# Synchronisation of the shared-expert row loads with the final x1 stores in a hybrid conv/attention/MoE kernel

A Trainium2 kernel in raw Bass, reviewed for correctness before it was run.

## The reference

~~~python
import math
import jax, jax.numpy as jnp
from jax import lax
import numpy as np
D_MODEL = 1024
BATCH = 1
SEQ = 1024
DEPTH = 1
EPS = 1e-6
D_CONV = D_MODEL // 2
CONV_K = 3
HEAD_DIM = 64
N_HEADS = (D_MODEL // 2) // HEAD_DIM
N_KV_HEADS = 2
GQA_GROUP = N_HEADS // N_KV_HEADS
D_ATTN = N_HEADS * HEAD_DIM
D_KV = N_KV_HEADS * HEAD_DIM
WINDOW = 128
BLK = 128
D_MIX = D_CONV + D_ATTN
D_IN_PROJ = 3 * D_CONV + D_ATTN + 2 * D_KV
N_EXPERTS = 64
TOP_K = 8
N_GROUPS = 8
TOPK_GROUPS = 4
D_EXPERT = D_MODEL // 4
ROUTED_SCALE = 2.5
MOE_BLK = 128
kernel_name = "hymba_conv_swa_sink_alibi_moe_block"
def _alibi_slopes(n_heads):
    return np.array([2.0 ** (-8.0 * (h + 1) / n_heads) for h in range(n_heads)], dtype=np.float32)
def rms_norm(x, w):
    xf = x.astype(jnp.float32)
    y = xf * lax.rsqrt(jnp.mean(xf * xf, axis=-1, keepdims=True) + EPS)
    return (y * w.astype(jnp.float32)).astype(x.dtype)
def short_conv_mixer(b_gate, c_gate, h, conv_w):
    S = h.shape[1]
    u = c_gate * h
    u_pad = jnp.pad(u, ((0, 0), (CONV_K - 1, 0), (0, 0)))
    v = conv_w[0] * u_pad[:, 0:S]
    for k in range(1, CONV_K):
        v = v + conv_w[k] * u_pad[:, k:k + S]
    return b_gate * v
def sliding_window_attention(q, k, v, sinks):
    Bsz, S = q.shape[0], q.shape[1]
    nb = S // BLK
    qb = q.reshape(Bsz, nb, BLK, N_KV_HEADS, GQA_GROUP, HEAD_DIM)
    kb = k.reshape(Bsz, nb, BLK, N_KV_HEADS, HEAD_DIM)
    vb = v.reshape(Bsz, nb, BLK, N_KV_HEADS, HEAD_DIM)
    pad = ((0, 0), (1, 0), (0, 0), (0, 0), (0, 0))
    kk = jnp.concatenate([jnp.pad(kb, pad)[:, :-1], kb], axis=2)
    vv = jnp.concatenate([jnp.pad(vb, pad)[:, :-1], vb], axis=2)
    s = jnp.einsum('bnqhgd,bnkhd->bhgnqk', qb, kk,
                   preferred_element_type=jnp.float32) * (HEAD_DIM ** -0.5)
    qi = jnp.arange(BLK)[:, None]
    kj = jnp.arange(2 * BLK)[None, :]
    dist = qi - kj + BLK
    key_pos = jnp.arange(nb)[:, None, None] * BLK - BLK + kj[None]
    mask = (dist >= 0)[None] & (dist < WINDOW)[None] & (key_pos >= 0)
    slopes = jnp.asarray(_alibi_slopes(N_HEADS)).reshape(N_KV_HEADS, GQA_GROUP)
    bias = -slopes[:, :, None, None, None] * dist.astype(jnp.float32)[None, None, None]
    s = jnp.where(mask, s + bias, -jnp.inf)
    sink = jnp.broadcast_to(
        sinks.astype(jnp.float32).reshape(1, N_KV_HEADS, GQA_GROUP, 1, 1, 1),
        s.shape[:-1] + (1,))
    p = jax.nn.softmax(jnp.concatenate([s, sink], axis=-1), axis=-1)[..., :-1]
    o = jnp.einsum('bhgnqk,bnkhd->bnqhgd', p.astype(vv.dtype), vv)
    return o.reshape(Bsz, S, N_HEADS * HEAD_DIM)
def swiglu(x, w_gate, w_up, w_down):
    return (jax.nn.silu(x @ w_gate) * (x @ w_up)) @ w_down
def moe_ffn(xf, w_router, router_bias, w_eg, w_eu, w_ed, w_sg, w_su, w_sd):
    N, D = xf.shape
    scores = jax.nn.sigmoid(xf.astype(jnp.float32) @ w_router.astype(jnp.float32))
    biased = scores + router_bias.astype(jnp.float32)
    grp = biased.reshape(N, N_GROUPS, N_EXPERTS // N_GROUPS)
    grp_score = lax.top_k(grp, 2)[0].sum(-1)
    _, top_groups = lax.top_k(grp_score, TOPK_GROUPS)
    group_mask = jax.nn.one_hot(top_groups, N_GROUPS, dtype=jnp.float32).sum(1) > 0
    expert_mask = jnp.repeat(group_mask, N_EXPERTS // N_GROUPS, axis=1)
    _, top_idx = lax.top_k(jnp.where(expert_mask, biased, -jnp.inf), TOP_K)
    top_w = jnp.take_along_axis(scores, top_idx, axis=1)
    top_w = top_w / jnp.sum(top_w, axis=-1, keepdims=True) * ROUTED_SCALE
    A = N * TOP_K
    flat_e = top_idx.reshape(-1)
    flat_tok = jnp.repeat(jnp.arange(N, dtype=jnp.int32), TOP_K)
    flat_w = top_w.reshape(-1)
    order = jnp.argsort(flat_e)
    sorted_e = flat_e[order]
    counts = jnp.bincount(flat_e, length=N_EXPERTS)
    starts = jnp.cumsum(counts) - counts
    padded = (counts + MOE_BLK - 1) // MOE_BLK * MOE_BLK
    pad_end = jnp.cumsum(padded)
    pad_start = pad_end - padded
    dest = pad_start[sorted_e] + (jnp.arange(A) - starts[sorted_e])
    n_blocks = -(-A // MOE_BLK) + N_EXPERTS
    P = n_blocks * MOE_BLK
    buf_tok = jnp.full((P,), N, dtype=jnp.int32).at[dest].set(flat_tok[order])
    buf_w = jnp.zeros((P,), jnp.float32).at[dest].set(flat_w[order])
    block_e = jnp.clip(jnp.searchsorted(pad_end, jnp.arange(n_blocks) * MOE_BLK, side='right'),
                       0, N_EXPERTS - 1)
    x_pad = jnp.concatenate([xf, jnp.zeros((1, D), xf.dtype)], axis=0)
    def expert_block(args):
        tok, e = args
        xb = x_pad[tok]
        return swiglu(xb, w_eg[e], w_eu[e], w_ed[e])
    y = lax.map(expert_block, (buf_tok.reshape(n_blocks, MOE_BLK), block_e)).reshape(P, D)
    y = y * buf_w[:, None].astype(y.dtype)
    routed = jnp.zeros((N + 1, D), y.dtype).at[buf_tok].add(y)[:N]
    return routed + swiglu(xf, w_sg, w_su, w_sd)
def setup_inputs(seed: int = 0) -> dict:
    key = jax.random.key(seed)
    ks = jax.random.split(key, 20)
    f32 = jnp.float32
    nrm = lambda k, shape, scale: jax.random.normal(k, shape, f32) * scale
    gain = lambda k, shape: 1.0 + 0.02 * jax.random.normal(k, shape, f32)
    L = DEPTH
    return {
        "x": jax.random.normal(ks[0], (BATCH, SEQ, D_MODEL), f32),
        "mix_norm_w": gain(ks[1], (L, D_MODEL)),
        "w_in": nrm(ks[2], (L, D_MODEL, D_IN_PROJ), D_MODEL ** -0.5),
        "conv_w": nrm(ks[3], (L, CONV_K, D_CONV), CONV_K ** -0.5),
        "q_norm_w": gain(ks[4], (L, HEAD_DIM)),
        "k_norm_w": gain(ks[5], (L, HEAD_DIM)),
        "sinks": nrm(ks[6], (L, N_HEADS), 0.5),
        "conv_out_norm_w": gain(ks[7], (L, D_CONV)),
        "attn_out_norm_w": gain(ks[8], (L, D_ATTN)),
        "w_out": nrm(ks[9], (L, D_MIX, D_MODEL), D_MIX ** -0.5),
        "ffn_norm_w": gain(ks[10], (L, D_MODEL)),
        "w_router": nrm(ks[11], (L, D_MODEL, N_EXPERTS), D_MODEL ** -0.5),
        "router_bias": nrm(ks[12], (L, N_EXPERTS), 0.01),
        "w_exp_gate": nrm(ks[13], (L, N_EXPERTS, D_MODEL, D_EXPERT), D_MODEL ** -0.5),
        "w_exp_up": nrm(ks[14], (L, N_EXPERTS, D_MODEL, D_EXPERT), D_MODEL ** -0.5),
        "w_exp_down": nrm(ks[15], (L, N_EXPERTS, D_EXPERT, D_MODEL), D_EXPERT ** -0.5),
        "w_sh_gate": nrm(ks[16], (L, D_MODEL, D_EXPERT), D_MODEL ** -0.5),
        "w_sh_up": nrm(ks[17], (L, D_MODEL, D_EXPERT), D_MODEL ** -0.5),
        "w_sh_down": nrm(ks[18], (L, D_EXPERT, D_MODEL), D_EXPERT ** -0.5),
    }
def reference(x, mix_norm_w, w_in, conv_w, q_norm_w, k_norm_w, sinks, conv_out_norm_w,
              attn_out_norm_w, w_out, ffn_norm_w, w_router, router_bias, w_exp_gate,
              w_exp_up, w_exp_down, w_sh_gate, w_sh_up, w_sh_down):
    Bsz, S, D = x.shape
    for l in range(DEPTH):
        u = rms_norm(x, mix_norm_w[l])
        proj = u @ w_in[l]
        b_gate, c_gate, h, q, k, v = jnp.split(
            proj, np.cumsum([D_CONV, D_CONV, D_CONV, D_ATTN, D_KV]).tolist(), axis=-1)
        y_conv = short_conv_mixer(b_gate, c_gate, h, conv_w[l])
        q = rms_norm(q.reshape(Bsz, S, N_HEADS, HEAD_DIM), q_norm_w[l])
        k = rms_norm(k.reshape(Bsz, S, N_KV_HEADS, HEAD_DIM), k_norm_w[l])
        v = v.reshape(Bsz, S, N_KV_HEADS, HEAD_DIM)
        y_attn = sliding_window_attention(q, k, v, sinks[l])
        y_mix = jnp.concatenate([rms_norm(y_conv, conv_out_norm_w[l]),
                                 rms_norm(y_attn, attn_out_norm_w[l])], axis=-1)
        x = x + y_mix @ w_out[l]
        xn = rms_norm(x, ffn_norm_w[l]).reshape(Bsz * S, D)
        x = x + moe_ffn(xn, w_router[l], router_bias[l], w_exp_gate[l], w_exp_up[l],
                        w_exp_down[l], w_sh_gate[l], w_sh_up[l], w_sh_down[l]).reshape(Bsz, S, D)
    return x
_drawn_inputs = setup_inputs
def setup_inputs(seed=0):
    import zlib
    import numpy as np
    out = dict(_drawn_inputs(seed))
    spreads = {}
    factors = {}
    for name, (base, spread) in spreads.items():
        noise = np.random.default_rng([zlib.crc32(name.encode()), seed]).standard_normal(out[name].shape)
        drawn = base * np.exp(spread * noise) if base else spread * noise
        out[name] = __import__('jax').numpy.asarray(drawn.astype(out[name].dtype))
    for name, factor in factors.items():
        out[name] = (out[name] * factor).astype(out[name].dtype)
    return out
~~~

## The kernel before

This version failed with a data race:

~~~text
RaceCondition: Single-core race (core 0)
WRITE(area) without proper synchronization with prior op READ(area) that updates x1_st to 112, but this WRITE only waited on x1_st >= 96. Both are SDMA packets (numbered per (queue, engine) ring, over the whole run, in the order their producers registered them): prior is packets on SWDGE queue 0 (qPoolDynamic) engines 0,1,2,3,4,5,6,7,8,9,10,11,12,13,14,15 (#65 on engine 0); current is packets on HWDGE queue of SP (qSPDynamicHW) engines 0,1,2,3,4,5,6,7,8,9,10,11,12,13,14,15 (#50 on engine 0): different DMA queues, and nothing but a waited semaphore orders packets across queues. Remedy: wait the [cut]
Prior Instruction I-570 :  PL DMACopy out=[dt.float32@x1_dram_set+786432:[[1024, 128], [1, 1024]]] in=[dt.float32@area_set+1024:[[14336, 128], [1, 1024]]] queue=qPoolDynamic mode=Copy oob_is_err=True cce_op=AluOpType.bypass single_packet=False ant_dge_precooked=False  update:S[x1_st]+=16
Current Instruction I-141 :  SP DMACopy out=[dt.float32@area_set+1024:[[14336, 128], [1, 1024]]] in=[dt.float32@xn_dram_set+131072:[[1024, 128], [1, 1024]]] queue=qSPDynamicHW mode=Copy oob_is_err=True cce_op=AluOpType.bypass single_packet=False ant_dge_precooked=True  update:S[r_ld1]+=16
~~~

Parts that the change does not touch are left out, as marked.

~~~python
from contextlib import ExitStack
import concourse.bass as bass
from concourse import mybir
F32 = mybir.dt.float32
BF16 = mybir.dt.bfloat16
I32 = mybir.dt.int32
ALU = mybir.AluOpType
ACT = mybir.ActivationFunctionType
AX = mybir.AxisListType
P = 128
EPS = 1e-6
BIG = 1e30
SCALE_ROUTED = 2.5
class Tile:
    def __init__(self, t):
        self.t, self.par, self.buf, self.use = t, t % 2, (t + 1) % 3, t // 3 + 1
        self.rows = slice(t * P, (t + 1) * P)
def hymba_moe(nc, x, mix_norm_w, w_in, conv_w, q_norm_w, k_norm_w, sinks, conv_out_norm_w, attn_out_norm_w,
              w_out, ffn_norm_w, w_router, router_bias, w_exp_gate, w_exp_up, w_exp_down, w_sh_gate, w_sh_up,
              w_sh_down, out):
    S, D = x.shape[1], x.shape[2]
    DC = conv_w.shape[2]
    HD = q_norm_w.shape[1]
    NH = sinks.shape[1]
    DA = NH * HD
    DIN = w_in.shape[2]
    DKV = (DIN - 3 * DC - DA) // 2
    NKV = DKV // HD
    HP = NH // NKV
    NE = w_router.shape[2]
    FE = w_exp_gate.shape[3]
    NG, TOPG, TOPK = 8, 4, 8
    EG = NE // NG
    NT = S // P
    KT = D // P
    FT = FE // P
    assert NT == 8 and KT == 8 and NKV == 2 and DC == DA == 512 and FT == 2
    HB = P // 2
    JMAX = S * TOPK // P + NE // 2
    JT = JMAX + 6
    MIN_JOBS = S * TOPK // P
    NSLOT = 4
    NSH = NT
    SLOTW = 3 * KT * FE
    x2, out2 = x[0], out[0]
    mixw_d, convw_d = mix_norm_w[0], conv_w[0]
    with ExitStack() as ctx:
        def sb(name, shape, dt=F32):
            return ctx.enter_context(nc.sbuf_tensor(name, shape, dt))
        def sem(name):
            return ctx.enter_context(nc.semaphore(name))
        u_dram = nc.dram_tensor("u_dram", [S + 2, DC], F32).ap()
        xn_dram = nc.dram_tensor("xn_dram", [S, D], F32).ap()
        x1_dram = nc.dram_tensor("x1_dram", [S, D], F32).ap()
        table = nc.dram_tensor("slot_table", [NE * S, 2], F32).ap()
        psP = ctx.enter_context(nc.psum_tensor("psP", [P, 2, 512], F32))
        psT = ctx.enter_context(nc.psum_tensor("psT", [P, 8, 128], F32))
        psW = ctx.enter_context(nc.psum_tensor("psW", [P, 4, 512], F32))
        WIN = KT * DIN
# ... lines 60 to 82 left out
        AREA = 14 * 1024
# ... lines 84 to 128 left out
        wsum = sb("wsum", [P, 2])
        w_all = sb("w_all", [P, NT, NE])
        m_all = sb("m_all", [P, NT, NE], BF16)
        msum = sb("msum", [P, NT + 1, NE], BF16)
        addr = mr
        tops = sb("tops", [P, 8])
# ... lines 135 to 144 left out
        gu1_at = at[0]
        cut(2 * D)
        xT = [cut(D).rearrange("p (k n) -> p k n", k=KT),
              bias[:, 0:NH // 2, :].rearrange("p h (a n) -> p (h a) n", n=P)]
        sg, hh = kv_sb[:, 0, :], kv_sb[:, 1, :]
        hT = cut(FE).rearrange("p (f n) -> p f n", f=FT)
        base = cut(2 * NE)
        tab_i = cut(JT).bitcast(I32)
        tab_w = cut(JT)
        GUW = KT * FE
        up1 = at[0] - gu1_at
        assert up1 >= GUW
        gu1 = area[:, gu1_at:gu1_at + 2 * up1].rearrange("p (m n) -> p m n", m=2)[:, :, 0:GUW]
        cut(GUW - (at[0] - gu1_at - up1))
        gu0 = cut(2 * GUW).rearrange("p (m n) -> p m n", m=2)
        gu_b = [gu0.rearrange("p m (k f) -> p m k f", k=KT), gu1.rearrange("p m (k f) -> p m k f", k=KT)]
        tabB_i = cut(JT)[0:HB, :].bitcast(I32)
        dn_b = wts[:, NSLOT * SLOTW:NSLOT * SLOTW + FT * D]
        cnt_i = sb("cnt_i", [NE, 2], I32)
        nb_row = sb("nb_row", [NE, P], BF16)
        jend_col = sb("jend_col", [NE, 1])
        ended = sb("ended", [NE, 2 * JT], BF16)
        ring_i = sb("ring_i", [P, JT + 1], I32)
        ringB_i = sb("ringB_i", [P, JT], I32)
        jend_f = bi.bitcast(I32)
        jend_i = sb("jend_i", [P, NE], I32)
        n_jobs = sb("n_jobs", [P, 10], I32)
        slot_i = sb("slot_i", [P, NT * 8], I32)
        pay = sb("pay", [P, NT, 8, 2])
        tok_i = sb("tok_i", [P, NT, 8], I32)
        gidx = sb("gidx", [P, 2], I32)
        sidx = [sb(f"sidx{b}", [HB, 2], I32) for b in range(2)]
        s_const_ld = sem("const_ld")
        s_mixw_ld = sem("mixw_ld")
        s_const_pool = sem("const_pool")
        s_const_dve = sem("const_dve")
        s_wout_ld = sem("wout_ld")
        s_init_st = sem("init_st")
        s_u_st = sem("u_st")
        s_u_ld = sem("u_ld")
        s_xn_st = sem("xn_st")
        s_x1_st = sem("x1_st")
        s_x_rms = sem("x_rms")
        s_uT_ready = sem("uT_ready")
        s_tx = sem("tx")
        s_txn = sem("txn")
        s_tqk = sem("tqk")
        s_ty = sem("ty")
        s_scores = sem("scores")
        s_pt = sem("pt")
        s_pv = sem("pv")
        s_proj = sem("proj")
        s_proj_out = sem("proj_out")
        s_logits = sem("logits")
        s_position = sem("position")
        s_outproj = sem("outproj")
        s_qk_norm = sem("qk_norm")
        s_qkT = sem("qkT")
        s_soft = sem("soft")
        s_exps = sem("exps")
        s_pT_ready = sem("pT_ready")
        s_o_norm = sem("o_norm")
        s_yc_sq = sem("yc_sq")
        s_ya_sq = sem("ya_sq")
        s_yc_rms = sem("yc_rms")
        s_ya_rms = sem("ya_rms")
        s_yc_scaled = sem("yc_scaled")
        s_ya_scaled = sem("ya_scaled")
        s_yT_ready = sem("yT_ready")
        s_u_ready = sem("u_ready")
        s_conv = sem("conv")
        s_x1_ready = sem("x1_ready")
        s_x1_sq = sem("x1_sq")
        s_xn_ready = sem("xn_ready")
        s_xnT_ready = sem("xnT_ready")
        s_sigm = sem("sigm")
        s_route = sem("route")
        s_pos_ready = sem("pos_ready")
        s_pre_pe = sem("pre_pe")
        s_post = sem("post")
        s_post_pe = sem("post_pe")
        s_n_jobs = sem("n_jobs_ready")
        s_slots = sem("slots")
        s_jobrow_pe = sem("jobrow_pe")
        s_jobrow = sem("jobrow_ready")
        s_tab_t = sem("tab_t")
        s_tab = sem("tab")
        s_sc_tab = sem("sc_tab")
        s_xg_t = sem("xg_t")
        s_gu = sem("gu")
        s_silu = sem("silu")
        s_h_ready = sem("h_ready")
        s_th = sem("th")
        s_hT_ready = sem("hT_ready")
        s_down = sem("down")
        s_y_ready = sem("y_ready")
        s_xT_ready = sem("xT_ready")
        s_idx_cp = sem("idx_cp")
        s_added = [sem("added_out"), sem("added_x1")]
        s_merged = sem("merged")
        s_jobs_ld = sem("jobs_ld")
        s_gu_copy = sem("gu_copy")
        s_dn_copy = sem("dn_copy")
        s_x_sq = sem("x_sq")
        x_ld = [sem(f"x_ld{b}") for b in range(3)]
        g_ld = [sem(f"g_ld{b}") for b in range(2)]
        r_ld = [sem(f"r_ld{b}") for b in range(2)]
        sh_st = [sem(f"sh_st{b}") for b in range(2)]
        win_ld = [sem(f"win_ld_{g}") for g in ("c", "h", "b", "q", "kv")]
        gu_ld = [sem(f"gu_ld{b}") for b in range(NSLOT)]
        dn_ld = [sem(f"dn_ld{b}") for b in range(NSLOT)]
        carried = {e.engine: sem(f"carried_{n}") for n, e in
                   (("sp", nc.sync), ("pool", nc.gpsimd), ("dve", nc.vector))}
        N_CONST = 11
        GROUPS = [("c", DC, DC), ("h", 2 * DC, DC), ("b", 0, DC), ("q", 3 * DC, DA), ("kv", 3 * DC + DA, 2 * DKV)]
        NGR = len(GROUPS)
        N_RT = NG + 17
        N_SL = 5
        CD = 13
        J_TAB = 3
        tiles = [Tile(t) for t in range(NT)]
        def front(step):
            for T in tiles:
                N = tiles[T.t + 1] if T.t + 1 < NT else None
                NN = tiles[T.t + 2] if T.t + 2 < NT else None
                step(T, N, NN, tiles[T.t - 1] if T.t else None)
        def routed_jobs(eng, c, jobs):
            pairs = eng.value_load(n_jobs[0:1, 2 + c:3 + c], min_val=MIN_JOBS // 2 - c, max_val=JMAX // 2)
            full = eng.value_load(n_jobs[0:1, 4 + c:5 + c], min_val=MIN_JOBS // 4 - c, max_val=JMAX // 4)
            with eng.Fori(0, full) as i:
                jobs(i * 2, (0, 1))
                jobs(i * 2 + 1, (0, 1))
            two = eng.alloc_register(f"two_{c}")
            eng.reg_load(two, n_jobs[0:1, 6 + c:7 + c])
            with eng.If_ne(two, 0):
                jobs(full * 2, (0, 1))
            one = eng.alloc_register(f"one_{c}")
            eng.reg_load(one, n_jobs[0:1, 8 + c:9 + c])
            with eng.If_ne(one, 0):
                jobs(pairs, (0,))
            return one
        def carry(eng):
            eng.sem_inc(carried[eng.engine], 1)
        def bc(ap, shape):
            return ap.to_broadcast(shape)
        block = ctx.enter_context(nc.Block())
        @block.sync
        def _(sp):
            def load_x(T):
                sp.dma_start(x_sb[:, T.buf], x2[T.rows, :]).then_inc(x_ld[T.buf], 16)
            load_x(tiles[0])
            for g, (_, c0, n) in enumerate(GROUPS):
                sp.dma_start(w_in_sb[:, :, c0:c0 + n], w_in[0].rearrange("(k p) n -> p k n", p=P)[:, :, c0:c0 + n]) \
                  .then_inc(win_ld[g], 16)
                if g == 2:
                    sp.wait_ge(s_const_pool, 15)
            load_x(tiles[1])
            sp.dma_start(w_out_sb, w_out[0].rearrange("(k p) n -> p k n", p=P)).then_inc(s_wout_ld, 16)
            load_x(tiles[2])
            sp.wait_ge(s_const_dve, 5)
            sp.dma_start(table.rearrange("(p q j) c -> p q (j c)", p=P, q=NE * S // (P * P)),
                         bc(tabT[:, 0:P, :].rearrange("p j c -> p (j c)").unsqueeze(1), [P, NE * S // (P * P), 2 * P])) \
              .then_inc(s_init_st, 16)
            sp.dma_start(u_dram[0:2, :], zrow[:, :]).then_inc(s_init_st, 16)
            sp.wait_ge(s_init_st, 32)
            def shift_u(T):
                sp.wait_ge(s_u_ready, T.t + 1)
                sp.dma_start(u_dram[T.t * P + 2:(T.t + 1) * P + 2, :], u_sb).then_inc(s_u_st, 16)
                sp.wait_ge(s_u_st, (T.t + 1) * 16)
                if T.t:
                    sp.wait_ge(s_conv, T.t * 6)
                sp.dma_start(u1, u_dram[T.t * P + 1:(T.t + 1) * P + 1, :]).then_inc(s_u_ld, 16)
                sp.dma_start(u2, u_dram[T.t * P:(T.t + 1) * P, :]).then_inc(s_u_ld, 16)
            shift_u(tiles[0])
            def step(T, N, NN, B):
                if B and NN:
                    sp.wait_ge(s_x1_st, T.t * 16)
                    sp.wait_ge(s_xn_ready, T.t * 3)
                    load_x(NN)
                if N:
                    shift_u(N)
            front(step)
            def load_gu(slot, gate, up):
                w = wts[:, slot * SLOTW:slot * SLOTW + 2 * GUW]
                sp.dma_start(w[:, 0:GUW], gate.rearrange("(p k) f -> p (k f)", k=KT)).then_inc(gu_ld[slot], 16)
                sp.dma_start(w[:, GUW:2 * GUW], up.rearrange("(p k) f -> p (k f)", k=KT)).then_inc(gu_ld[slot], 16)
            def load_dn(slot, down):
                w = wts[:, slot * SLOTW + 2 * GUW:(slot + 1) * SLOTW]
                sp.dma_start(w, down.rearrange("(p k) f -> p (k f)", k=FT)).then_inc(dn_ld[slot], 16)
            def load_w(slot, gate, up, down):
                load_gu(slot, gate, up)
                load_dn(slot, down)
            sp.wait_ge(s_proj, NT * NGR)
            load_w(0, w_sh_gate[0], w_sh_up[0], w_sh_down[0])
            load_w(1, w_exp_gate[0, 0], w_exp_up[0, 0], w_exp_down[0, 0])
            load_w(2, w_exp_gate[0, 1], w_exp_up[0, 1], w_exp_down[0, 1])
            def shared_rows(j, par):
                sp.dma_start(xg[:, par], xn_dram[bass.ds(j * P, P), :]).then_inc(r_ld[par], 16)
            sp.wait_ge(s_x1_ready, NT)
            sp.wait_ge(s_xn_st, 16 * (NT - 1))
            shared_rows(0, 0)
            shared_rows(1, 1)
            sp.wait_ge(s_xn_st, 16 * NT)
            sp.wait_ge(s_x1_st, 16 * NT)
            sp.wait_ge(s_pv, NT)
            load_w(3, w_exp_gate[0, 2], w_exp_up[0, 2], w_exp_down[0, 2])
            def shared_out(j, par):
                sp.wait_ge(s_y_ready, j + 1)
                sp.dma_start(out2[bass.ds(j * P, P), :], ysb[:, par]).then_inc(sh_st[par], 16)
            for j in range(NSH):
                if j + 2 < NSH:
                    sp.wait_ge(s_xg_t, j + 1)
                    shared_rows(j + 2, j % 2)
                if j >= 1:
                    shared_out(j - 1, (j - 1) % 2)
            def expert(w, e):
                return w[0, bass.ds(e, 1)].rearrange("a k f -> (a k) f")
            sp.wait_ge(s_down, NSH)
            load_w(0, w_exp_gate[0, 3], w_exp_up[0, 3], w_exp_down[0, 3])
            shared_out(NSH - 1, (NSH - 1) % 2)
            sp.wait_ge(s_n_jobs, 4)
            with sp.Fori(0, (NE - NSLOT) // NSLOT) as i:
                for k in range(NSLOT):
                    e = i * NSLOT + NSLOT + k
                    slot = (k + 1) % NSLOT
                    ended_at = sp.value_load(jend_i[0:1, bass.ds(e - NSLOT, 1)], min_val=0, max_val=JMAX)
                    sp.wait_ge(s_gu, ended_at + NSH)
                    load_gu(slot, expert(w_exp_gate, e), expert(w_exp_up, e))
                    sp.wait_ge(s_down, ended_at + NSH)
                    load_dn(slot, expert(w_exp_down, e))
            n = sp.value_load(n_jobs[0:1, 0:1], min_val=MIN_JOBS, max_val=JMAX)
            for b in range(2):
                sp.wait_ge(s_added[b], n * 16)
            sp.wait_ge(s_merged, 8 * S // P)
            carry(sp)
        @block.gpsimd
        def _(pool):
            def const(dst, src):
                pool.dma_start(dst, src, allow_slow_non_contiguous=True).then_inc(s_const_ld, 16)
            pool.dma_start(mixw[:, :], mix_norm_w[0].rearrange("(k p) -> p k", p=P),
                           allow_slow_non_contiguous=True).then_inc(s_mixw_ld, 16)
            nc.gpsimd.memset(minus_half[:, :], -0.5).then_inc(s_const_pool, 1)
            nc.gpsimd.memset(ident[:, :], 0.0).then_inc(s_const_pool, 1)
            pool.wait_ge(s_const_pool, 2)
            nc.gpsimd.affine_select(out=ident[:, :], in_=ident[:, :], compare_op=ALU.not_equal, fill=1.0, base=0,
                                    pattern=[[-1, P]], channel_multiplier=1).then_inc(s_const_pool, 1)
            def rsqrt(out_, in_, n, sem_, before):
                pool.wait_ge(sem_, before)
                nc.gpsimd.tensor_tensor(out_, in_, minus_half[:, 0:n], ALU.pow).then_inc(sem_, 1)
            def rsqrt_x(T):
                rsqrt(st_x[:, 2:3], st_x[:, 1:2], 1, s_x_rms, T.t * 2 + 1)
            rsqrt_x(tiles[0])
            const(outw[:, 0:KT // 2], conv_out_norm_w[0].rearrange("(k p) -> p k", p=P))
            const(outw[:, KT // 2:KT], attn_out_norm_w[0].rearrange("(k p) -> p k", p=P))
            for h in range(NKV):
                const(qw[h * HD:(h + 1) * HD, :], q_norm_w[0].rearrange("(p a) -> p a", a=1))
                const(kw[h * HD:(h + 1) * HD, :], k_norm_w[0].rearrange("(p a) -> p a", a=1))
            const(sink[:, :], sinks[0].partition_broadcast(P))
            const(convw[:, :, :].rearrange("p k n -> p (k n)"), conv_w[0].rearrange("k n -> (k n)").partition_broadcast(P))
            const(ffnw[:, :], ffn_norm_w[0].partition_broadcast(P))
            const(rbias[:, :], router_bias[0].partition_broadcast(P))
            const(wr[:, :, :].rearrange("p k n -> p (k n)"), w_router[0].rearrange("(p k) n -> p (k n)", k=KT))
            nc.gpsimd.memset(ones_bf[:, :], 1.0).then_inc(s_const_pool, 1)
            nc.gpsimd.memset(tri_bf[:, :], 1.0).then_inc(s_const_pool, 1)
            nc.gpsimd.memset(upper_bf[:, :], 1.0).then_inc(s_const_pool, 1)
            nc.gpsimd.memset(gtri[:, :, :], 1.0).then_inc(s_const_pool, 1)
            pool.wait_ge(s_const_pool, 7)
            nc.gpsimd.affine_select(out=tri_bf[:, :], in_=tri_bf[:, :], compare_op=ALU.is_gt, fill=0.0, base=0,
                                    pattern=[[1, P]], channel_multiplier=-1).then_inc(s_const_pool, 1)
            nc.gpsimd.affine_select(out=upper_bf[:, 0:NE], in_=upper_bf[:, 0:NE], compare_op=ALU.is_gt, fill=0.0,
                                    base=0, pattern=[[1, NE]], channel_multiplier=-1).then_inc(s_const_pool, 1)
            nc.gpsimd.affine_select(out=upper_bf[:, NE:2 * NE], in_=upper_bf[:, NE:2 * NE], compare_op=ALU.is_ge,
                                    fill=0.0, base=0, pattern=[[1, NE]], channel_multiplier=-1) \
                .then_inc(s_const_pool, 1)
            nc.gpsimd.affine_select(out=gtri[:, :, :], in_=gtri[:, :, :], compare_op=ALU.is_gt, fill=0.0, base=0,
                                    pattern=[[1, NG], [-1, NG]], channel_multiplier=0).then_inc(s_const_pool, 1)
            nc.gpsimd.iota(dist_i, pattern=[[-P, 2], [-1, P]], base=P, channel_multiplier=1) \
                .then_inc(s_const_pool, 1)
            nc.gpsimd.iota(iota_ji, pattern=[[1, 2], [2, JT]], base=0, channel_multiplier=0).then_inc(s_const_pool, 1)
            nc.gpsimd.iota(eo_i, pattern=[[S, NE]], base=0, channel_multiplier=0).then_inc(s_const_pool, 1)
            nc.gpsimd.iota(tok_i[:, :, :], pattern=[[P, NT], [0, 8]], base=0, channel_multiplier=1) \
                .then_inc(s_const_pool, 1)
            def store(T):
                pool.wait_ge(s_xn_ready, (T.t + 1) * 3)
                pool.dma_start(xn_dram[T.rows, :], xn).then_inc(s_xn_st, 16)
                pool.dma_start(x1_dram[T.rows, :], x_sb[:, T.buf]).then_inc(s_x1_st, 16)
            def rsqrt_qk(T):
                rsqrt(st_q[:, 2, :], st_q[:, 1, :], NH + NKV, s_qk_norm, T.t * 8 + 5)
            def rsqrt_yc(T):
                rsqrt(st_y[:, 2, 0:1], st_y[:, 1, 0:1], 1, s_yc_rms, T.t * 2 + 1)
            def rsqrt_ya(T):
                rsqrt(st_y[:, 2, 1:2], st_y[:, 1, 1:2], 1, s_ya_rms, T.t * 2 + 1)
            def rsqrt_xn(T):
                rsqrt(st_n[:, 2:3], st_n[:, 1:2], 1, s_xn_ready, T.t * 3 + 1)
            def scatter_slots(t):
                if t == 0:
                    pool.wait_ge(s_init_st, 32)
                pool.wait_ge(s_slots, N_SL * (t + 1))
                for j in range(8):
                    n = t * 8 + j
                    pool.indirect_dma_start(out=table[:, :],
                                            out_offset=bass.IndirectOffsetOnAxis(ap=slot_i[:, n:n + 1], axis=0),
                                            in_=pay[:, t, j, :], in_offset=None).then_inc(s_sc_tab, 16)
            rsqrt_qk(tiles[0])
            rsqrt_x(tiles[1])
            rsqrt_yc(tiles[0])
            def step(T, N, NN, B):
                if B:
                    rsqrt_xn(B)
                    store(B)
                if T.t >= 2:
                    scatter_slots(T.t - 2)
                rsqrt_ya(T)
                if N:
                    rsqrt_qk(N)
                if NN:
                    rsqrt_x(NN)
                if N:
                    rsqrt_yc(N)
            front(step)
            rsqrt_xn(tiles[-1])
            store(tiles[-1])
            scatter_slots(NT - 2)
            scatter_slots(NT - 1)
            pool.wait_ge(s_sc_tab, 16 * NT * 8)
            pool.wait_ge(s_jobrow, 4)
            for b in range(2):
                pool.indirect_dma_start(out=tabT[0:JMAX, b * HB:(b + 1) * HB, :].rearrange("p j c -> p (j c)"),
                                        out_offset=None, in_=table.rearrange("(r j) c -> r (j c)", j=HB),
                                        in_offset=bass.IndirectOffsetOnAxis(ap=jobrow_i[:, b:b + 1], axis=0),
                                        bounds_check=NE * S // HB - 1, oob_is_err=False).then_inc(s_jobs_ld, 16)
            def gather(j, par, copies):
                pool.wait_ge(s_xg_t, j - 1)
                nc.gpsimd.tensor_copy(gidx[:, par:par + 1], tab_i[:, bass.ds(j - NSH, 1)]).then_inc(s_idx_cp, 1)
                pool.wait_ge(s_idx_cp, copies + 1)
                carry(pool)
                pool.indirect_dma_start(out=xg[:, par], out_offset=None, in_=xn_dram[:, :],
                                        in_offset=bass.IndirectOffsetOnAxis(ap=gidx[:, par:par + 1], axis=0),
                                        bounds_check=S - 1, oob_is_err=False).then_inc(g_ld[par], 16)
            def scatter(j, par, copies):
                nc.gpsimd.tensor_copy(sidx[0][:, par:par + 1], tab_i[0:HB, bass.ds(j - NSH, 1)]).then_inc(s_idx_cp, 1)
                nc.gpsimd.tensor_copy(sidx[1][:, par:par + 1], tabB_i[:, bass.ds(j - NSH, 1)]).then_inc(s_idx_cp, 1)
                pool.wait_ge(s_idx_cp, copies + 2)
                pool.wait_ge(s_y_ready, j + 1)
                for b in range(2):
                    r = slice(b * HB, (b + 1) * HB)
                    pool.wait_ge(s_added[b], (j - NSH) * 16)
                    carry(pool)
                    pool.indirect_dma_start(out=(out2, x1_dram)[b][:, :],
                                            out_offset=bass.IndirectOffsetOnAxis(ap=sidx[b][:, par:par + 1], axis=0),
                                            in_=ysb[r, par], in_offset=None, bounds_check=S - 1,
                                            oob_is_err=False, compute_op=ALU.add).then_inc(s_added[b], 16)
            pool.wait_ge(s_tab, 3)
            gather(NSH, 0, 0)
            gather(NSH + 1, 1, 1)
            gather(NSH + 2, 0, 2)
            gather(NSH + 3, 1, 3)
            pool.wait_ge(s_x1_st, 16 * NT)
            for b in range(2):
                pool.wait_ge(sh_st[b], 8 * NSH)
            pool.wait_ge(s_n_jobs, 4)
            n = pool.value_load(n_jobs[0:1, 0:1], min_val=MIN_JOBS, max_val=JMAX)
            def jobs(i, ks):
                for k in ks:
                    j = i * 2 + (NSH + k)
                    gather(j + 4, k, i * 6 + (4 + 3 * k))
                    scatter(j, k, i * 6 + (5 + 3 * k))
            routed_jobs(pool, 0, jobs)
            pool.wait_ge(g_ld[0], ((n + 5) // 2) * 16)
            pool.wait_ge(g_ld[1], ((n + 4) // 2) * 16)
            for b in range(2):
                pool.wait_ge(s_added[b], n * 16)
            carry(pool)
            rows = 2 * P
            for a in range(S // rows):
                pool.dma_start(out2[a * rows:(a + 1) * rows, :].rearrange("(p r) n -> p (r n)", r=2),
                               x1_dram[a * rows:(a + 1) * rows, :].rearrange("(p r) n -> p (r n)", r=2),
                               accum_op=ALU.add, max_dma_last_dim=8192).then_inc(s_merged, 16)
            pool.wait_ge(s_merged, 16 * S // rows)
        @block.tensor
        def _(pe):
            def mm(out_, lhsT, rhs, start, stop):
                return nc.tensor.matmul(out_, lhsT, rhs, start=start, stop=stop)
            def t_x(T):
                pe.wait_ge(x_ld[T.buf], T.use * 16)
                if T.t == 1:
                    pe.wait_ge(s_uT_ready, 1)
                for k in range(KT):
                    i = nc.tensor.transpose(psT[:, k, :], x_sb[:, T.buf, k * P:(k + 1) * P], ident[:, :])
                i.then_inc(s_tx, 1)
            def project(T, g, ks=range(KT)):
                _, c0, n = GROUPS[g]
                bank = (NGR * T.t + g) % 2
                if 0 in ks:
                    if g == 0:
                        pe.wait_ge(s_uT_ready, T.t + 1)
                    if T.t or g >= 2:
                        pe.wait_ge(s_proj_out, T.t * NGR + (g - 1))
                for k in ks:
                    i = mm(psP[:, bank, 0:n], uT[:, k, :], w_in_sb[:, k, c0:c0 + n], k == 0, k == KT - 1)
                if KT - 1 in ks:
# ... lines 546 to 720 left out
            TL = tiles[-1]
            t_xn(TL)
            router(TL)
            pe.wait_ge(s_xnT_ready, NT)
            t_job(0, 0, r_ld, 1)
            pe.wait_ge(s_proj_out, NT * NGR)
            pe.wait_ge(gu_ld[0], 32)
            gate_up(0, 0)
            position(TL)
            t_job(1, 1, r_ld, 1)
            gate_up(1, 1, range(0, 2))
            pe.wait_ge(s_pos_ready, NT)
            mm(psW[0:NE, 1, 0:1], msum[:, NT, :], ones_bf[:, 0:1], True, True).then_inc(s_pre_pe, 1)
            gate_up(1, 1, range(2, 4))
            pe.wait_ge(s_post, 4)
# ... lines 736 to 780 left out
        def _(act):
            A = nc.scalar.activation
# ... lines 783 to 893 left out
            TL = tiles[-1]
# ... lines 895 to 938 left out
        def _(dve):
            V = nc.vector
# ... lines 941 to 1195 left out
            TL = tiles[-1]
            x1_add(TL)
            xn_make(TL)
            dve.wait_ge(s_xn_st, 16 * NT)
            read_xT(0, 0)
            route(TL)
# ... lines 1202 to 1211 left out
            V.tensor_copy(nb_row[:, :], bc(nb2[:, 1:2], [NE, P])).then_inc(s_post, 1)
            dve.wait_ge(s_txn, NT)
            dve.wait_ge(s_x1_st, 16 * NT)
            dve.wait_ge(s_post_pe, 1)
            V.tensor_copy(jend_col[:, :], psW[0:NE, 0, 2 * NE:2 * NE + 1]).then_inc(s_post, 1)
# ... lines 1217 to 1309 left out
_INS = ["x", "mix_norm_w", "w_in", "conv_w", "q_norm_w", "k_norm_w", "sinks", "conv_out_norm_w", "attn_out_norm_w",
        "w_out", "ffn_norm_w", "w_router", "router_bias", "w_exp_gate", "w_exp_up", "w_exp_down", "w_sh_gate",
        "w_sh_up", "w_sh_down"]
def kernel(**inputs):
# ... lines 1314 to 1319 left out
    for name in _INS:
        a = _np.ascontiguousarray(inputs[name])
        arrays[f"in_{name}_dram"] = a
        args.append(nc.dram_tensor(f"in_{name}_dram", a.shape, _mybir.dt.from_np(a.dtype), kind="ExternalInput").ap())
    shape = inputs["x"].shape
    args.append(nc.dram_tensor("out_0_dram", shape, _mybir.dt.from_np(_np.dtype("float32")),
# ... lines 1326 to 1330 left out
~~~

## The change

After the front half has run over eight token tiles, the sync engine loads the first two blocks of normalised rows into `xg` so that the shared expert can start while tile 7 is still finishing. `xg` reuses the area that held two of the three `x_sb` buffers. The change makes the sync engine wait until the x1 stores of tiles 0 to 6 have left those buffers. Tile 7's store, which uses the third buffer, stays overlapped with the loads.

~~~diff
--- before.py
+++ after.py
@@ -341,8 +341,9 @@
             def shared_rows(j, par):
                 sp.dma_start(xg[:, par], xn_dram[bass.ds(j * P, P), :]).then_inc(r_ld[par], 16)
             sp.wait_ge(s_x1_ready, NT)
             sp.wait_ge(s_xn_st, 16 * (NT - 1))
+            sp.wait_ge(s_x1_st, 16 * (NT - 1))
             shared_rows(0, 0)
             shared_rows(1, 1)
             sp.wait_ge(s_xn_st, 16 * NT)
             sp.wait_ge(s_x1_st, 16 * NT)
~~~

## The check

The check is the build for the chip, then a run in the instruction-level simulator with its race detector on. The run must end, and the outputs must be finite and agree with the reference within bounds. The ways it can end:

A. it passes
B. a data race: two accesses to the same memory (SBUF, PSUM or DRAM) that nothing orders, a PSUM bank conflict among them
C. a semaphore race: a wait that different increments can meet, or an increment or clear that is not ordered with a wait and can change what the wait sees
D. deadlock or hang: instructions wait on each other for ever, whether the build finds the cycle, the simulator stops, or the run times out
E. NaN or inf turns up in an output or on the way
F. wrong values: finite, but they differ from the reference by more than the check allows
G. a read of memory that was never written or still holds another tile's data, or an access out of bounds
H. the build refuses the kernel: no space, an operand or instruction that the hardware rules do not allow, or a check of the builder such as low-precision accumulation
I. the chip stops the program with an error

## The review, before the run

**Which bytes collide.** The race message puts `xg[:,1]` at area+1024, width 1024, the same bytes as `x_sb[:,1]`. So `xg` covers elements 0–2047 of the area, which are `x_sb` buffers 0 and 1. `Tile.buf = (t+1) % 3` gives the last users: tile 5 in buffer 0, tile 6 in buffer 1, tile 7 in buffer 2. Each `store(T)` adds 16 to `s_x1_st`, so tile 5 brings it to 96, tile 6 to 112 and tile 7 to 128. The reported prior read is row 768, tile 6, value 112. The new `sp.wait_ge(s_x1_st, 16 * (NT - 1))` waits for exactly 112. It stands before both `shared_rows(0, 0)` and `shared_rows(1, 1)`. Tile 7's buffer is outside `xg`, so 128 is not needed here.

**Other accesses to those two buffers.** `store(6)` follows `pool.wait_ge(s_xn_ready, (T.t + 1) * 3)`, so tile 6's squares and xn computation precede the store that the new wait covers. The earlier transposes and the x1 add are also behind `sp.wait_ge(s_x1_ready, NT)`. Safe.

**Source rows.** Blocks 0 and 1 read `xn_dram` rows 0–255, and `s_xn_st >= 112` covers tiles 0–6. The row loads in the later loop come after `sp.wait_ge(s_xn_st, 16 * NT)`. Safe.

**Is 112 an unambiguous value?** The Trainium skill's DMA page warns that two DMAs in flight on one semaphore can fill a threshold together. If `store(7)` could be issued while `store(6)` is unfinished, engine increments of tile 7 could help reach 112.
- For T = 1..5 this is closed. Pool's `rsqrt_x(NN)` needs the load of T+2, which SP issues only after `sp.wait_ge(s_x1_st, T.t * 16)`. `store(T)` comes later in pool order.
- Those SP waits stop at 80, yet the message says the racing write already had x1_st >= 96. Some left-out code waits for 96, and SP inherits it.
- A wait of `T.t * 16` in the vector engine's `xn_make` fits. `xn_make(6)` would give 96, it precedes `x1_add(7)`, and `s_x1_ready >= 8` passes that on to SP.
- `xn_make(7)` would then wait for 112 before `s_xn_ready` reaches 24, so `store(7)` cannot overlap `store(6)`.

This is inferred from the message, because the line is not shown. It deserves the least trust.

**Deadlock.** `store(6)` is issued in pool step 7, before `rsqrt_ya(7)`. Tile 7's attention-output norm, and so `x1_add(7)`, needs that rsqrt. When SP passes `s_x1_ready >= 8`, the store has already been issued and needs nothing further from SP. The new wait must end.

**Later parts the earlier run did not reach.**
- `read_xT(0, 0)` runs after `s_xn_st >= 128` but before the vector engine waits for `s_x1_st >= 128`. It is safe if `xT[0]` lies beyond `x_sb[:,2]` (2048–3071). With `xg` and a 2048-wide `ysb` placed first, plus the visible `cut(2 * D)`, `xT[0]` starts at 6144, and all cuts total 14002 of 14336. That placement is consistent, though the `ysb` line is not shown.
- The vector engine waits for x1_st 128 early in the post-routing work, before `jend_col`. SP also waits for it before slot 3's weights.
- `r_ld[par]` keeps one load per parity outstanding, gated by `s_xg_t`. The change does not alter its counts.
- The gathers into `xg` wait `s_xg_t >= j - 1`, so the shared block of the same parity has been transposed first.
- `sh_st[b]` reaches 64 from four blocks of each parity, matching `8 * NSH`.
- The final accumulate waits for all `s_added` and then for `s_merged`.

**Build, values, NaN.** One semaphore wait adds no space and no operand. Shapes, dtypes and arithmetic are unchanged.

The remaining risk is a second overlap of the early shared-expert start with tile 7's tail, in code that the earlier run stopped before reaching.

A 0.74, B 0.13, C 0.06, D 0.02, E 0.005, F 0.025, G 0.01, H 0.005, I 0.005

Forecast: A

## The result

The version failed with a semaphore race.

~~~text
SemaphoreRace: Pool (I-603) increments semaphore 109:x1_st from 112 to 128 and is not ordered after SP (I-141)'s wait for it >= 112, which can be met by Pool (I-571) (incremented it to 112) and also by this update: on hardware the wait may pass after either.
~~~

## The repair

A later version passed the same check. Against the failing version:

~~~diff
--- before.py
+++ after.py
@@ -177,19 +177,19 @@
         s_const_ld = sem("const_ld")
         s_mixw_ld = sem("mixw_ld")
         s_const_pool = sem("const_pool")
         s_const_dve = sem("const_dve")
         s_wout_ld = sem("wout_ld")
         s_init_st = sem("init_st")
         s_u_st = sem("u_st")
         s_u_ld = sem("u_ld")
         s_xn_st = sem("xn_st")
-        s_x1_st = sem("x1_st")
+        x1_st = [sem(f"x1_st{b}") for b in range(2)]
         s_x_rms = sem("x_rms")
         s_uT_ready = sem("uT_ready")
         s_tx = sem("tx")
         s_txn = sem("txn")
         s_tqk = sem("tqk")
         s_ty = sem("ty")
         s_scores = sem("scores")
         s_pt = sem("pt")
         s_pv = sem("pv")
@@ -312,19 +312,19 @@
                 sp.dma_start(u_dram[T.t * P + 2:(T.t + 1) * P + 2, :], u_sb).then_inc(s_u_st, 16)
                 sp.wait_ge(s_u_st, (T.t + 1) * 16)
                 if T.t:
                     sp.wait_ge(s_conv, T.t * 6)
                 sp.dma_start(u1, u_dram[T.t * P + 1:(T.t + 1) * P + 1, :]).then_inc(s_u_ld, 16)
                 sp.dma_start(u2, u_dram[T.t * P:(T.t + 1) * P, :]).then_inc(s_u_ld, 16)
             shift_u(tiles[0])
             def step(T, N, NN, B):
                 if B and NN:
-                    sp.wait_ge(s_x1_st, T.t * 16)
+                    sp.wait_ge(x1_st[B.par], (B.t // 2 + 1) * 16)
                     sp.wait_ge(s_xn_ready, T.t * 3)
                     load_x(NN)
                 if N:
                     shift_u(N)
             front(step)
             def load_gu(slot, gate, up):
                 w = wts[:, slot * SLOTW:slot * SLOTW + 2 * GUW]
                 sp.dma_start(w[:, 0:GUW], gate.rearrange("(p k) f -> p (k f)", k=KT)).then_inc(gu_ld[slot], 16)
                 sp.dma_start(w[:, GUW:2 * GUW], up.rearrange("(p k) f -> p (k f)", k=KT)).then_inc(gu_ld[slot], 16)
@@ -336,23 +336,23 @@
                 load_dn(slot, down)
             sp.wait_ge(s_proj, NT * NGR)
             load_w(0, w_sh_gate[0], w_sh_up[0], w_sh_down[0])
             load_w(1, w_exp_gate[0, 0], w_exp_up[0, 0], w_exp_down[0, 0])
             load_w(2, w_exp_gate[0, 1], w_exp_up[0, 1], w_exp_down[0, 1])
             def shared_rows(j, par):
                 sp.dma_start(xg[:, par], xn_dram[bass.ds(j * P, P), :]).then_inc(r_ld[par], 16)
             sp.wait_ge(s_x1_ready, NT)
             sp.wait_ge(s_xn_st, 16 * (NT - 1))
-            sp.wait_ge(s_x1_st, 16 * (NT - 1))
+            sp.wait_ge(x1_st[0], 8 * NT)
             shared_rows(0, 0)
             shared_rows(1, 1)
             sp.wait_ge(s_xn_st, 16 * NT)
-            sp.wait_ge(s_x1_st, 16 * NT)
+            sp.wait_ge(x1_st[1], 8 * NT)
             sp.wait_ge(s_pv, NT)
             load_w(3, w_exp_gate[0, 2], w_exp_up[0, 2], w_exp_down[0, 2])
             def shared_out(j, par):
                 sp.wait_ge(s_y_ready, j + 1)
                 sp.dma_start(out2[bass.ds(j * P, P), :], ysb[:, par]).then_inc(sh_st[par], 16)
             for j in range(NSH):
                 if j + 2 < NSH:
                     sp.wait_ge(s_xg_t, j + 1)
                     shared_rows(j + 2, j % 2)
@@ -422,19 +422,19 @@
             nc.gpsimd.iota(dist_i, pattern=[[-P, 2], [-1, P]], base=P, channel_multiplier=1) \
                 .then_inc(s_const_pool, 1)
             nc.gpsimd.iota(iota_ji, pattern=[[1, 2], [2, JT]], base=0, channel_multiplier=0).then_inc(s_const_pool, 1)
             nc.gpsimd.iota(eo_i, pattern=[[S, NE]], base=0, channel_multiplier=0).then_inc(s_const_pool, 1)
             nc.gpsimd.iota(tok_i[:, :, :], pattern=[[P, NT], [0, 8]], base=0, channel_multiplier=1) \
                 .then_inc(s_const_pool, 1)
             def store(T):
                 pool.wait_ge(s_xn_ready, (T.t + 1) * 3)
                 pool.dma_start(xn_dram[T.rows, :], xn).then_inc(s_xn_st, 16)
-                pool.dma_start(x1_dram[T.rows, :], x_sb[:, T.buf]).then_inc(s_x1_st, 16)
+                pool.dma_start(x1_dram[T.rows, :], x_sb[:, T.buf]).then_inc(x1_st[T.par], 16)
             def rsqrt_qk(T):
                 rsqrt(st_q[:, 2, :], st_q[:, 1, :], NH + NKV, s_qk_norm, T.t * 8 + 5)
             def rsqrt_yc(T):
                 rsqrt(st_y[:, 2, 0:1], st_y[:, 1, 0:1], 1, s_yc_rms, T.t * 2 + 1)
             def rsqrt_ya(T):
                 rsqrt(st_y[:, 2, 1:2], st_y[:, 1, 1:2], 1, s_ya_rms, T.t * 2 + 1)
             def rsqrt_xn(T):
                 rsqrt(st_n[:, 2:3], st_n[:, 1:2], 1, s_xn_ready, T.t * 3 + 1)
             def scatter_slots(t):
@@ -494,19 +494,20 @@
                     pool.indirect_dma_start(out=(out2, x1_dram)[b][:, :],
                                             out_offset=bass.IndirectOffsetOnAxis(ap=sidx[b][:, par:par + 1], axis=0),
                                             in_=ysb[r, par], in_offset=None, bounds_check=S - 1,
                                             oob_is_err=False, compute_op=ALU.add).then_inc(s_added[b], 16)
             pool.wait_ge(s_tab, 3)
             gather(NSH, 0, 0)
             gather(NSH + 1, 1, 1)
             gather(NSH + 2, 0, 2)
             gather(NSH + 3, 1, 3)
-            pool.wait_ge(s_x1_st, 16 * NT)
+            pool.wait_ge(x1_st[0], 8 * NT)
+            pool.wait_ge(x1_st[1], 8 * NT)
             for b in range(2):
                 pool.wait_ge(sh_st[b], 8 * NSH)
             pool.wait_ge(s_n_jobs, 4)
             n = pool.value_load(n_jobs[0:1, 0:1], min_val=MIN_JOBS, max_val=JMAX)
             def jobs(i, ks):
                 for k in ks:
                     j = i * 2 + (NSH + k)
                     gather(j + 4, k, i * 6 + (4 + 3 * k))
                     scatter(j, k, i * 6 + (5 + 3 * k))
@@ -1206,19 +1207,20 @@
             dve.wait_ge(s_pre_pe, 1)
             V.tensor_scalar(cnt_i[:, 0:1], psW[0:NE, 1, 0:1], 1.0, float(HB - 1), ALU.max, ALU.add).then_inc(s_post, 1)
             dve.wait_ge(s_post, 1)
             V.tensor_scalar(cnt_i[:, 1:2], cnt_i[:, 0:1], 6, None, ALU.arith_shift_right).then_inc(s_post, 1)
             dve.wait_ge(s_post, 2)
             V.tensor_copy(nb2[:, 1:2], cnt_i[:, 1:2]).then_inc(s_post, 1)
             dve.wait_ge(s_post, 3)
             V.tensor_copy(nb_row[:, :], bc(nb2[:, 1:2], [NE, P])).then_inc(s_post, 1)
             dve.wait_ge(s_txn, NT)
-            dve.wait_ge(s_x1_st, 16 * NT)
+            dve.wait_ge(x1_st[0], 8 * NT)
+            dve.wait_ge(x1_st[1], 8 * NT)
             dve.wait_ge(s_post_pe, 1)
             V.tensor_copy(jend_col[:, :], psW[0:NE, 0, 2 * NE:2 * NE + 1]).then_inc(s_post, 1)
             dve.wait_ge(s_post, 5)
             V.tensor_scalar(ended[:, :], iota_j[:, :], jend_col[:, 0:1], None, ALU.is_ge).then_inc(s_post, 1)
             V.tensor_copy(base, psW[:, 0, 0:2 * NE]).then_inc(s_post, 1)
             V.memset(ring_i[:, 0:1], 0).then_inc(s_post, 1)
             dve.wait_ge(s_post, 8)
             V.tensor_scalar(jend_f[:, :], base[:, NE:2 * NE], 1.0, None, ALU.add).then_inc(s_post, 1)
             dve.wait_ge(s_post, 9)
~~~

## Why

**The fault.** The added line is `sp.wait_ge(s_x1_st, 16 * (NT - 1))`, a wait for 112. It is SP's only wait for that value: the waits in `step` run from 16 to 80, and the other one is 128. It counts on a semaphore that tile 7's store also increments, through `pool.dma_start(x1_dram[T.rows, :], x_sb[:, T.buf]).then_inc(s_x1_st, 16)`.

Each store adds 16, so tile 6 takes the count from 96 to 112 and tile 7 from 112 to 128. The message names exactly these two: Pool I-571 reaches 112, and Pool I-603 goes from 112 to 128.

In Pool's order, `store(tiles[6])` is issued in the last trip of `front`. `rsqrt_xn(tiles[-1])` and `store(tiles[-1])` follow. Before tile 7's store, Pool waits for `s_xn_ready` at 24. Pool has no wait on `s_x1_st` until the 128 after the first gathers, so issuing tile 7's store does not require tile 6's x1 store to have completed. Tile 7's store also does not wait for SP to pass its 112.

The 16 of a Pool DMA arrive as separate +1s from its engines. From 96, sixteen +1s reach 112. They can be tile 6's sixteen, or eight engines finishing both tiles while eight have finished neither. In the second case SP passes although part of `x_sb[:,1]` may not have been read yet. That is the overwrite the wait was meant to stop.

**No hidden order.** The repair deletes the name `s_x1_st`. Its hunks hold every use: the store, SP's three waits, Pool's 128 and the vector engine's 128. A use elsewhere would have failed in the passing version. So no vector-engine step between the two stores waits on this semaphore.

**The repair.** The store now increments `x1_st[T.par]`, and SP waits `sp.wait_ge(x1_st[0], 8 * NT)`. Semaphore 0 receives tiles 0, 2, 4 and 6, four times 16, which is 64. This is its final value. Tile 7 increments the other semaphore, so nothing but tile 6's completion can finish the count. These lines cure the fault rather than silence the check.

Tile 5 uses buffer 0 and has odd parity, so SP no longer counts it before `shared_rows(0, 0)`. Its store precedes both of tile 6's stores on Pool's queue. The first failure already credited SP with 96, which is tile 5, before any x1 wait for it existed. The passing run accepts this order.

**Lines that only follow the split.** `sp.wait_ge(x1_st[B.par], (B.t // 2 + 1) * 16)` is the same condition as before, tile T−1's store. The three waits for 128 become waits for 64 on each semaphore; on SP only index 1 remains to be waited for.

A smaller change would be to wait for the final 128 before `shared_rows(0, 0)`, at the cost of the overlap with tile 7. Not run.

**Not settled.** `sp.wait_ge(s_xn_st, 16 * (NT - 1))` has the same form and passes in the repaired version. A wait for the previous xn store before the single `xn` buffer is rewritten would explain it, but no printed line shows one.

## On a chip

The same early pass is possible on a chip: the Trainium skill's page "DMA: Bandwidth & Descriptors" says two DMAs in flight on one semaphore can fill a threshold together, and reports stale data measured on trn2 from it. Here SP could then overwrite `x_sb[:,1]` during tile 6's store, so `x1_dram` rows 768 to 895 could receive normalised rows; how often the timing allows this was not run.

## The review in hindsight

The review stated the right mechanism and then closed it. The step that went wrong is: "Those SP waits stop at 80, yet the message says the racing write already had x1_st >= 96. Some left-out code waits for 96, and SP inherits it." From that it built a wait in `xn_make` and concluded that "`store(7)` cannot overlap `store(6)`".

The printed code offers another source for 96. SP waits `sp.wait_ge(s_xn_st, 16 * (NT - 1))`, which needs tile 6's xn store. In `store`, each tile's xn store is issued before its x1 store, all on Pool's queue. So tile 6's xn store comes after tile 5's x1 store, which brings x1_st to 96, and just before tile 6's own x1 store. The skill page it cited says an engine's semaphore increment lands only after that engine's earlier writes. That would give exactly 96 and leave 112 uncovered, with no extra wait.

With 96 explained this way, nothing visible ordered I-603 behind tile 6's store or behind SP's wait, and C should have led. The review did mark the inference as its least trusted place, yet gave C 0.06. Its reading of buffers, tiles and counts was right, and the data race was indeed gone as the first failure.

## What to carry to other kernels

When a fix adds a wait for an intermediate value of a DMA semaphore, find each later increment and a line that holds it back until the wait has passed or the earlier DMAs have completed. If no such line exists, give the in-flight transfers separate semaphores, so that the value waited for is the last one that semaphore can reach. When a tool message credits an engine with a value, derive it first from the printed waits and queue order before supposing an unseen wait.
